# A change to a kernel

A Trainium2 kernel in Tile. Each change is traced through the code before it is run; then its result is given, and at the end why.

## The inputs

From the reference program:

~~~python
D_MODEL = 1024
BATCH = 1
SEQ = 128
DEPTH = 2
DEC_BATCH = 1
DEC_SEQ = 1024
PAST_LEN = 128
GRID_W = 64
D_FF = 4 * D_MODEL
EPS = 1e-6
D_RNN = D_MODEL // 2
RNN_BLOCKS = 8
RNN_BLOCK = D_RNN // RNN_BLOCKS
CONV_W = 4
LRU_C = 8.0
D_POOL = D_MODEL // 2
POOL_WINDOWS = (2, 4, 8, 16)
POOL_GROUP = D_POOL // len(POOL_WINDOWS)
N_HEADS = 16
QK_NOPE = 64
QK_ROPE = 32
V_HEAD = 64
Q_RANK = 384
KV_RANK = 256
ROPE_BASE = 10000.0
Q_BLOCK = 128
kernel_name = "hybrid_rglru_pool_mla_dit_step"
~~~

The reference program's inputs, by name, type and shape:

~~~text
x_prompt: float32 [1, 128, 1024]
x_sample: float32 [1, 1024, 1024]
state_l0_lru: float32 [1, 2, 512]
cache_l1_ckv: float32 [1, 128, 256]
cache_l1_kpe: float32 [1, 128, 32]
c: float32 [1, 1024]
c_ctx: float32 [1024]
l0_w_mod: float32 [1024, 6144]
l0_b_mod: float32 [6144]
l0_g_mix: float32 [1024]
l0_g_ffn: float32 [1024]
l0_w_in: float32 [1024, 1536]
l0_conv_w: float32 [4, 512]
l0_conv_b: float32 [512]
l0_lru_w_a: float32 [2, 8, 64, 64]
l0_lru_b_a: float32 [2, 512]
l0_lru_w_i: float32 [2, 8, 64, 64]
l0_lru_b_i: float32 [2, 512]
l0_lru_lam: float32 [2, 512]
l0_pool_w: float32 [4, 128, 128]
l0_pool_scale: float32 [512]
l0_w_out: float32 [1024, 1024]
l0_ffn_w1: float32 [1024, 4096]
l0_ffn_w2: float32 [4096, 1024]
l1_w_mod: float32 [1024, 6144]
l1_b_mod: float32 [6144]
l1_g_mix: float32 [1024]
l1_g_ffn: float32 [1024]
l1_w_in: float32 [1024, 672]
l1_g_q: float32 [384]
l1_w_qb: float32 [384, 1536]
l1_g_kv: float32 [256]
l1_w_kvb: float32 [256, 2048]
l1_w_out: float32 [1024, 1024]
l1_ffn_w1: float32 [1024, 4096]
l1_ffn_w2: float32 [4096, 1024]
g_final: float32 [1024]
~~~

## The kernel

This version passes the check below.

~~~python
import numpy as np
import concourse.bass as bass
import concourse.tile as tile
from concourse import mybir
from concourse.masks import make_identity
F32 = mybir.dt.float32
F32R = mybir.dt.float32r
AF = mybir.ActivationFunctionType
OP = mybir.AluOpType
AX = mybir.AxisListType
PSUM = bass.MemoryType.PSUM
DRAM = bass.MemoryType.DRAM
_E = mybir.EngineType
MANUAL = {_E.PE, _E.DVE}
P = 128
D = 1024
KT = D // P
NS = 1024
NP = 128
T = NS + NP
CH = 384
NC = T // CH
SPLIT = NS - 2 * CH
GAP = 8
TL = T + GAP
POFF = NS + GAP
LCH = [(0, 384), (384, 384), (768, 392)]
PADW = TL + 16
NK = T + NP
DFF = 4096
EPS = 1e-6
HEADS = 16
QR = 384
KVR = 256
SCALE = 96.0 ** -0.5
WINDOWS = (2, 4, 8, 16)
V_BMOD = [0, 48]
V_GMIX = [96, 112]
V_GFFN = [104, 120]
V_GFIN = 128
V_CW = 136
V_CB = 152
V_BA = 156
V_BI = 164
V_LAM = 172
V_PS = 180
V_H0 = 184
V_GQ = 192
V_GKV = 195
V_N = 200
SB, TB, GB, OB = 3, 3, 1, 1
ORDER = {"pe": "Q0 Q1 Q2 T0 T1 T2 P F", "act": "Y X H0 H1 E0 E1 E2 H2", "ve": "Y X M0 M1 M2 B L0 L1 L2"}
def body(tc, A, O):
    with tc.manual_schedule(engines={mybir.EngineType.PE}):
        emit(tc, A, O)
def emit(tc, A, O):
    nc = tc.nc
    act = nc.scalar.activation
    ve = nc.vector
    po = nc.gpsimd
    mm = nc.tensor.matmul
    def pool(name, bufs=1, side="left", space=None):
        kw = dict(name=name, bufs=bufs, reuse_waits="tile")
        if space is not None:
            kw["space"] = space
        if space != DRAM:
            kw["side"] = side
        else:
            kw.pop("reuse_waits")
        return tc.tile_pool(**kw)
    class Scope:
        def __init__(self, *a, **k):
            self.cm = pool(*a, **k)
            self.p = self.cm.__enter__()
            self.n = a[0]
            self.i = 0
        def t(self, shape, dt=F32, tag=None, bufs=None):
            self.i += 1
            nm = f"{self.n}_{tag or 't'}_{self.i}"
            kw = dict(name=nm)
            kw["tag"] = tag or nm
            if bufs is not None:
                kw["bufs"] = bufs
            return self.p.tile(list(shape), dt, **kw)
        def close(self):
            self.cm.__exit__(None, None, None)
    cs = Scope("const")
    dr = Scope("dram", space=DRAM)
    wp = Scope("w")
    state = dict(ps=Scope("ps", space=PSUM), wl=Scope("wl"))
    def bank():
        return state["ps"].t([P, 512], tag="b", bufs=8)
    cond = cs.t([P, KT, 2])
    nc.sync.dma_start(cond, A["cond"])
    vec = cs.t([P, V_N])
    nc.sync.dma_start(vec, A["vecs"])
    ident = cs.t([P, P])
    make_identity(nc, ident)
    ones = cs.t([P, P])
    ve.memset(ones, 1.0)
    epst = cs.t([P, 1])
    ve.memset(epst, EPS)
    edge = cs.t([P, 4, 16])
    gq = cs.t([P, 3])
    ve.tensor_scalar(gq, vec[:, V_GQ:V_GQ + 3], SCALE, None, op0=OP.mult)
    sil = cs.t([P, KT, 2])
    act(sil, cond, AF.Silu)
    mod = [cs.t([P, 48, 2]) for _ in range(2)]
    sc_mix = [cs.t([P, KT, 2]) for _ in range(2)]
    sc_ffn = [cs.t([P, KT, 2]) for _ in range(2)]
    def split(hi, lo, src, eng=ve):
        if eng is None:
            po.tensor_scalar(hi, src, 1.0, 0.0, op0=OP.mult, op1=OP.add)
            eng = po
        else:
            act(hi, src, AF.Copy)
        eng.tensor_tensor(lo, src, hi.bitcast(F32), op=OP.subtract)
    def mm3(out, wh, wl, hh, hl, start, stop):
        mm(out, wh, hh, start=start, stop=False)
        mm(out, wh, hl, start=False, stop=False)
        mm(out, wl, hh, start=False, stop=stop)
    def load(src, cols=1024, scope=None):
        raw = (scope or wp).t([P, 1024], tag="raw", bufs=8 if scope else 3)
        nc.sync.dma_start(raw[:, :cols], src)
        return raw[:, :cols]
    def parts(raw, scope=None, tag="hl", bufs=3, eng=ve):
        s = scope or state["wl"]
        cols = raw.shape[-1]
        h = s.t([P, cols], F32R, tag=tag + "h", bufs=bufs)
        l = s.t([P, cols], F32R, tag=tag + "l", bufs=bufs)
        split(h, l, raw, eng=eng)
        return h, l
    def unit(src, cols=1024, scope=None, tag="hl", bufs=3):
        return parts(load(src, cols), scope, tag, bufs)
    def mod_scale(l, which):
        o, g0, f0 = ((sc_mix, V_GMIX, 8), (sc_ffn, V_GFFN, 32))[which]
        g = vec[:, g0[l]:g0[l] + KT].unsqueeze(2).to_broadcast([P, KT, 2])
        ve.scalar_tensor_tensor(o[l], mod[l][:, f0:f0 + KT, :], 1.0, g, op0=OP.add, op1=OP.mult)
    def mod_steps(l, r, scope=None):
        pm = bank()
        ve.memset(pm, 0.0)
        for k in range(KT):
            raw = load(A[f"w_mod{l}"][k * P:(k + 1) * P, r * 1024:(r + 1) * 1024], scope=scope)
            for hf in range(2):
                g = 32 * (2 * (k % 2) + hf)
                mm(pm[g:g + 2, :], sil[:, k, :], raw[:, hf * 512:(hf + 1) * 512],
                   start=k < 2, stop=k >= KT - 2, tile_position=(0, g))
            yield
        row = (scope or wp).t([P, 512], tag="raw", bufs=8 if scope else 3)
        act(row, pm, AF.Copy)
        tp = bank()
        for b in range(4):
            nc.tensor.transpose(tp[:, b * P:(b + 1) * P], row[:, b * P:(b + 1) * P], ident)
        tv = tp.rearrange("p (b g s) -> p g b s", g=4, s=32)
        dst = mod[l][:, r * 8:(r + 1) * 8, :].rearrange("p (h b) q -> p h b q", h=2)
        bm = vec[:, V_BMOD[l] + r * 8:V_BMOD[l] + (r + 1) * 8].rearrange("p (h b) -> p h b", h=2)
        ve.tensor_tensor(dst, tv[:, 0:2, :, 0:2], bm.unsqueeze(3).to_broadcast([P, 2, 4, 2]), op=OP.add)
        ve.tensor_tensor(dst, tv[:, 2:4, :, 0:2], dst, op=OP.add)
        if r in (1, 4):
            mod_scale(l, r // 4)
        yield
    def mod_slow(l, r, s):
        acc = [s.t([P, CH], tag="acc", bufs=2) for _ in range(2)]
        for k in range(KT):
            raw = s.t([P, CH], tag="sq", bufs=2)
            nc.sync.dma_start(raw, A[f"w_mod{l}"][k * P:(k + 1) * P, r * CH:(r + 1) * CH])
            for q in range(2):
                if k == 0:
                    ve.tensor_scalar(acc[q], raw, sil[:, k, q:q + 1], None, op0=OP.mult)
                else:
                    ve.scalar_tensor_tensor(acc[q], raw, sil[:, k, q:q + 1], acc[q], op0=OP.mult, op1=OP.add)
        pm = bank()
        ve.memset(pm, 0.0)
        yield
        for q in range(2):
            mm(pm[32 * q:32 * q + 2, :CH], ones[:, 0:2], acc[q], start=True, stop=True, tile_position=(0, 32 * q))
        row = s.t([P, CH], tag="rs", bufs=2)
        act(row, pm[:, :CH], AF.Copy)
        yield
        tp = bank()
        for b in range(3):
            nc.tensor.transpose(tp[:, b * P:(b + 1) * P], row[:, b * P:(b + 1) * P], ident)
        tv = tp[:, :CH].rearrange("p (b g s) -> p b g s", g=4, s=32)
        bm = vec[:, V_BMOD[l] + r * 3:V_BMOD[l] + (r + 1) * 3]
        ve.tensor_tensor(mod[l][:, r * 3:(r + 1) * 3, :], tv[:, :, 0:2, 0], bm.unsqueeze(2).to_broadcast([P, 3, 2]),
                         op=OP.add)
    def run(*gens):
        for g in gens:
            for _ in g:
                pass
    def groups(c):
        if c < NC - 1:
            return [(0, CH, 0)]
        return [(0, SPLIT, 0), (SPLIT, CH, 1)]
    class Norm:
        def __init__(self, n, scope):
            self.n, self.s = n, scope
            self.acc, self.rs = {}, {}
        def square(self, c, x, eng=po, acc=None):
            if c not in self.acc:
                self.acc[c] = self.s.t([P, CH], tag="acc", bufs=2) if acc is None else acc
                act(self.acc[c], x, AF.Square)
            else:
                q = self.s.t([P, CH], tag="sq", bufs=2)
                act(q, x, AF.Square)
                eng.tensor_tensor(self.acc[c], self.acc[c], q, op=OP.add)
        def stat(self, c, then=None, inplace=False):
            yield 2.5
            a = self.acc.pop(c)
            b = bank()
            for j in range(CH // P):
                mm(b[:, j:j + 1], a[:, j * P:(j + 1) * P], ones[:, 0:1], start=True, stop=True)
            col = cs.t([P, 4], tag="col", bufs=2)[:, :CH // P]
            act(col, b[:, :CH // P], AF.Sqrt, bias=epst, scale=1.0 / self.n)
            ve.reciprocal(col, col)
            for j in range(CH // P):
                ve.tensor_scalar(a[:, j * P:(j + 1) * P], ident, col[:, j:j + 1], None, op0=OP.mult)
            yield 1.8
            b = bank()
            for j in range(CH // P):
                mm(b[:, j * P:(j + 1) * P], ones, a[:, j * P:(j + 1) * P], start=True, stop=True)
            self.rs[c] = a if inplace else self.s.t([P, CH], tag="rs", bufs=2)
            act(self.rs[c], b[:, :CH], AF.Copy)
            if then:
                then(c)
    def modulate(norm, x, c, hs, l, ffn, lo_eng=(po, ve), inplace=False):
        scl = (sc_ffn if ffn else sc_mix)[l]
        sh0 = 24 if ffn else 0
        hh, hl = hs[c]
        for k in range(KT):
            xn = x[c][:, k, :]
            if not inplace:
                xn = norm.s.t([P, CH], tag="xn", bufs=2)
                ve.tensor_tensor(xn, x[c][:, k, :], norm.rs[c], op=OP.mult)
            for a, b, g in groups(c):
                ve.tensor_scalar(xn[:, a:b], xn[:, a:b], scl[:, k, g:g + 1],
                                 mod[l][:, sh0 + k, g:g + 1], op0=OP.mult, op1=OP.add)
            split(hh[:, k, :], hl[:, k, :], xn, eng=lo_eng[k % len(lo_eng)])
    ahead = []
    def tick(us):
        for g in list(ahead):
            g[1] -= us
            if g[1] <= 0:
                g[1] = next(g[0], None)
                if g[1] is None:
                    ahead.remove(g)
    def begin(g):
        ahead.append([g, next(g)])
    class Tail:
        def __init__(self, norm, x, apply=None):
            self.norm, self.x, self.apply, self.due = norm, x, apply, []
        def after(self, c, m):
            self.norm.square(c, self.x[c][:, m, :])
            if m == KT - 1:
                begin(self.norm.stat(c, self.ready))
        def ready(self, c):
            if self.apply:
                self.apply(c)
            else:
                self.due.append(c)
    def accum(x, b, m, c, gate, gap=0):
        for a, e, g in groups(c):
            o = gap if g else 0
            xv = x[c][:, m, a:e]
            ve.scalar_tensor_tensor(xv, b[:, a + o:e + o], gate[:, m, g:g + 1], xv, op0=OP.mult, op1=OP.add)
    def project(u, hs, c):
        b = bank()
        wh, wl = u
        hh, hl = hs[c]
        for k in range(KT):
            mm3(b[:, :CH], wh[:, k * P:(k + 1) * P], wl[:, k * P:(k + 1) * P], hh[:, k, :], hl[:, k, :],
                k == 0, k == KT - 1)
        tick(3.9)
        return b
    def chunk_pairs(s, n):
        return [(s.t([P, KT, CH], F32R), s.t([P, KT, CH], F32R)) for _ in range(n)]
    ht = Scope("ht")
    hs = chunk_pairs(ht, NC)
    sg = Scope("gslot", side="right")
    gslot = lambda: sg.t([P, PADW], tag="g", bufs=4)
    ns = Scope("n0", side="right")
    xin = [ns.t([P, KT, CH]) for _ in range(NC)]
    nm = Norm(D, ns)
    def first_norm(c):
        for k in range(KT):
            nm.square(c, xin[c][:, k, :], eng=(ve, po)[k % 2])
        yield from nm.stat(c)
        for k in range(KT):
            ve.tensor_tensor(xin[c][:, k, :], xin[c][:, k, :], nm.rs[c], op=OP.mult)
    w0 = lambda m: unit(A["w_in0"][m])
    lam = vec[:, V_LAM:V_LAM + 8]
    kap = cs.t([P, 8])
    kap2 = cs.t([P, 8])
    lst = cs.t([P, 8])
    tl = cs.t([P, 4, 8])
    l0, l1, l2, l3 = (tl[:, j, :] for j in range(4))
    def decay():
        act(l0, lam, AF.Abs)
        act(l1, l0, AF.Tanh, scale=1.0 / 16)
        ve.tensor_scalar(l2, l1, 1.0, None, op0=OP.add)
        ve.reciprocal(l3, l2)
        ve.tensor_scalar(l2, l1, -1.0, 1.0, op0=OP.mult, op1=OP.add)
        ve.tensor_tensor(l0, l2, l3, op=OP.mult)
        for _ in range(3):
            ve.tensor_tensor(l0, l0, l0, op=OP.mult)
        ve.tensor_scalar(l1, l0, 2.0, None, op0=OP.add)
        ve.reciprocal(l2, l1)
        ve.tensor_tensor(l1, l0, l2, op=OP.mult)
        ve.tensor_tensor(l2, l1, l1, op=OP.mult)
        ve.memset(l3, 1.0 / 15)
        for j in (13, 11, 9, 7, 5, 3, 1):
            ve.tensor_tensor(l3, l3, l2, op=OP.mult)
            ve.tensor_scalar(l3, l3, 1.0 / j, None, op0=OP.add)
        ve.tensor_tensor(l3, l3, l1, op=OP.mult)
        ve.tensor_scalar(l2, lam, -1.0, 0.0, op0=OP.mult, op1=OP.max)
        ve.scalar_tensor_tensor(kap, l3, 2.0, l2, op0=OP.mult, op1=OP.add)
        ve.tensor_scalar(kap, kap, 4.0, None, op0=OP.mult)
        ve.tensor_scalar(kap2, kap, -2.0, None, op0=OP.mult)
    st = Scope("start", side="right")
    decay()
    with tc.manual_schedule(engines={mybir.EngineType.SP}):
        ms = mod_steps(0, 1, st)
        for _ in range(KT):
            next(ms)
        nc.sync.dma_start(xin[0], A["x"][0])
        run(ms)
        u3 = {3: w0(11)}
        ms = mod_steps(0, 0, st)
        nst = first_norm(0)
        for k in range(KT):
            next(ms)
            if k in (0, 1, 5):
                next(nst, None)
        nc.sync.dma_start(xin[1], A["x"][1])
        u3[2] = w0(10)
        u3[1] = w0(9)
        nc.sync.dma_start(xin[2], A["x"][2])
        nc.sync.dma_start(edge, A["edge"])
    run(nst)
    run(ms)
    st.close()
    modulate(nm, xin, 0, hs, 0, False, inplace=True)
    def evac(dst, off, b, c, f):
        act(dst[:, off + c * CH:off + c * CH + (CH if c < 2 else SPLIT)], b[:, :(CH if c < 2 else SPLIT)], f)
        if c == 2:
            act(dst[:, off + POFF:off + POFF + NP], b[:, SPLIT:CH], f)
    def pads(t, p0):
        po.memset(t[:, 0:p0], 0.0)
        po.memset(t[:, p0 + NS:p0 + POFF], 0.0)
        po.memset(t[:, p0 + TL:PADW], 0.0)
    pbs = {}
    for g in (3, 2, 1):
        pbs[g] = gslot()
        pads(pbs[g], 8)
    n1, n2 = first_norm(1), first_norm(2)
    def first_units(*cm):
        for c, m in cm:
            evac(pbs[m], 8, project(u3[m], hs, c), c, AF.Copy)
    next(n1)
    first_units((0, 3))
    next(n1)
    first_units((0, 2))
    run(n1)
    modulate(nm, xin, 1, hs, 0, False, inplace=True)
    next(n2)
    first_units((0, 1))
    next(n2)
    first_units((1, 3))
    run(n2)
    modulate(nm, xin, 2, hs, 0, False, inplace=True)
    ns.close()
    u = w0(8)
    first_units((1, 2), (1, 1), (2, 3), (2, 2), (2, 1))
    sr = Scope("ring", side="right")
    sl = Scope("slots", side="right")
    ring = lambda: sr.t([P, TL], tag="r", bufs=10)
    cslot = lambda: sl.t([P, PADW], tag="c", bufs=4)
    def conv(m, xr):
        xc = cslot()[:, :TL]
        ve.tensor_scalar(xc, xr[:, 0:TL], vec[:, V_CW + m:V_CW + m + 1], vec[:, V_CB + m:V_CB + m + 1],
                         op0=OP.mult, op1=OP.add)
        for k in range(1, 4):
            ve.scalar_tensor_tensor(xc, xr[:, k:k + TL], vec[:, V_CW + 4 * k + m:V_CW + 4 * k + m + 1], xc,
                                    op0=OP.mult, op1=OP.add)
        return xc
    def gates(m, xc):
        xh = sl.t([P, TL], F32R, tag="xh", bufs=1)
        xl = sl.t([P, TL], F32R, tag="xl", bufs=1)
        split(xh, xl, xc, eng=po)
        gh, gl = parts(load(A["w_gate"][m], 512), sl, "wg", 1)
        yield
        out = []
        for d in range(2):
            for g in range(2):
                wc = slice((2 * d + g) * P, (2 * d + g + 1) * P)
                bias = vec[:, (V_BA, V_BI)[g] + 4 * d + m:(V_BA, V_BI)[g] + 4 * d + m + 1]
                z = ring()
                for o, n in LCH:
                    b = bank()
                    mm3(b[:, :n], gh[:, wc], gl[:, wc], xh[:, o:o + n], xl[:, o:o + n], True, True)
                    act(z[:, o:o + n], b[:, :n], AF.Sigmoid, bias=bias)
                out.append(z)
        yield out
    hst = {}
    def lru(m, xc, z):
        R, I = [z[0], z[2]], [z[1], z[3]]
        S = [ring() for _ in range(2)]
        Q = [ring() for _ in range(2)]
        for d in range(2):
            act(S[d], R[d], AF.Tanh, scale=kap[:, 4 * d + m:4 * d + m + 1])
        for d in range(2):
            act(R[d], R[d], AF.Exp, scale=kap2[:, 4 * d + m:4 * d + m + 1])
        for d in range(2):
            po.tensor_scalar(R[d], R[d], 1.0, 1.0, op0=OP.mult, op1=OP.add)
            ve.scalar_tensor_tensor(Q[d], S[d], 1.0, R[d], op0=OP.add, op1=OP.mult)
            ve.scalar_tensor_tensor(R[d], Q[d], -4.0, R[d], op0=OP.add, op1=OP.mult)
            po.tensor_scalar(Q[d], R[d], -0.5, -1.0, op0=OP.mult, op1=OP.add)
            po.tensor_tensor(I[d], I[d], xc, op=OP.mult)
        for d in range(2):
            last = act(S[d], S[d], AF.Sqrt)
        for d in range(2):
            ve.scalar_tensor_tensor(S[d], S[d], -0.5, R[d], op0=OP.mult, op1=OP.mult)
            ve.tensor_tensor(I[d], S[d], I[d], op=OP.mult)
            h = R[d]
            for a, e, init in ((0, NS, vec[:, V_H0 + 4 * d + m:V_H0 + 4 * d + m + 1]), (POFF, TL, 0.0)):
                r = slice(a, e) if d == 0 else slice(e - 1, a - 1 if a else None, -1)
                ve.tensor_tensor_scan(h[:, r], Q[d][:, r], I[d][:, r], init, op0=OP.mult, op1=OP.add)
        ve.tensor_copy(lst[:, m:m + 1], R[0][:, TL - 1:TL])
        ve.tensor_copy(lst[:, 4 + m:5 + m], R[1][:, POFF:POFF + 1])
        for a, e in ((0, NS), (POFF, TL)):
            ve.tensor_tensor(xc[:, a:e], R[0][:, a:e], R[1][:, a:e], op=OP.add)
        hst[m] = xc
        return last
    def rnn_out(m, y):
        act(y[:, :TL], y[:, :TL], AF.Gelu_apprx_tanh)
        for a, e in ((0, NS), (POFF, TL)):
            ve.tensor_tensor(y[:, a:e], hst[m][:, a:e], y[:, a:e], op=OP.mult)
    def windows(g, pb):
        w = WINDOWS[g]
        tmp = [cslot(), cslot()]
        cur, k, n, i = pb, 1, PADW, 0
        while k < w:
            nx = tmp[i % 2]
            n -= k
            (po, ve)[i % 2].tensor_tensor(nx[:, :n], cur[:, :n], cur[:, k:k + n], op=OP.add)
            cur, k, i = nx, 2 * k, i + 1
        s0 = 8 - w // 2
        for off, j in ((0, 0), (POFF, 0), (NS - 8, 8), (TL - 8, 8)):
            e = cur[:, s0 + off:s0 + off + 8]
            po.tensor_tensor(e, e, edge[:, g, j:j + 8], op=OP.mult)
        d = tmp[i % 2][:, :TL]
        ve.scalar_tensor_tensor(d, cur[:, s0:s0 + TL], 1.0 / w, pb[:, 8:8 + TL], op0=OP.mult, op1=OP.subtract)
        dh = sl.t([P, TL], F32R, tag="xh", bufs=1)
        dl = sl.t([P, TL], F32R, tag="xl", bufs=1)
        split(dh, dl, d, eng=po)
        yield
        for o, n in LCH:
            b = bank()
            mm3(b[:, :n], pw[0][:, g * P:(g + 1) * P], pw[1][:, g * P:(g + 1) * P],
                dh[:, o:o + n], dl[:, o:o + n], True, True)
            act(pb[:, o:o + n], b[:, :n], AF.Copy, scale=vec[:, V_PS + g:V_PS + g + 1])
        nc.sync.dma_start(pd[g][:, :NS], pb[:, :NS])
        nc.sync.dma_start(pd[g][:, NS:], pb[:, POFF:TL])
        yield
    mods = iter([s for r in (2, 3, 4, 5) for s in [(r, i) for i in range(KT + 1)]])
    mgen = {}
    def mod_bg(n):
        for _ in range(n):
            s = next(mods, None)
            if s is not None:
                if s[0] not in mgen:
                    mgen[s[0]] = mod_steps(0, s[0])
                next(mgen[s[0]])
    pd = dr.t([4, P, T])
    pw = parts(load(A["w_pool"], 512), sl, "wg", 1)
    wnd = {g: windows(g, pbs[g]) for g in (3, 2, 1)}
    next(wnd[3])
    ys, xr, xcs, gl_ = {}, {}, {}, {}
    def gate_products(m):
        return lru(m, xcs[m], next(gl_[m]))
    def hook(w, c):
        nonlocal last
        if c:
            mod_bg(2)
        if w == 8 and c == 2:
            wnd[0] = windows(0, pbs[0])
        at = {(8, 1): 3, (0, 0): 2, (0, 2): 1, (1, 1): 0}.get((w, c))
        if at is not None:
            next(wnd[at])
            if at:
                next(wnd[at - 1])
        if w < 4 and c == 2:
            xcs[w] = conv(w, xr[w])
        g = {(2, 0): (None, 0), (2, 2): (0, 1), (3, 2): (1, 2), (4, 2): (2, 3), (5, 2): (3, None)}.get((w, c))
        if g:
            if g[0] is not None:
                last = gate_products(g[0])
            if g[1] is not None:
                gl_[g[1]] = gates(g[1], xcs[g[1]])
                next(gl_[g[1]])
    last = None
    order = (8, 0, 1, 2, 3, 4, 5, 6, 7)
    for i, w in enumerate(order):
        if i + 1 < len(order):
            un = w0(order[i + 1])
        else:
            us0 = [unit(A["l0_w_out"][k * P:(k + 1) * P, :]) for k in (4, 5)]
        if w == 8:
            dst, off = pbs.setdefault(0, gslot()), 8
        elif w < 4:
            dst, off = xr.setdefault(w, gslot()), 2
        else:
            dst, off = ys.setdefault(w - 4, gslot()), 0
        if off:
            pads(dst, off)
        else:
            po.memset(dst[:, NS:POFF], 0.0)
        for c in range(NC):
            evac(dst, off, project(u, hs, c), c, AF.Copy)
            hook(w, c)
        u = un
    with tc.issue_after(last.ins if hasattr(last, "ins") else last):
        for m in range(4):
            rnn_out(m, ys[m])
    mod_bg(99)
    sl.close()
    sr.close()
    ht.close()
    sw = Scope("wo", side="right")
    pair = lambda: (sw.t([P, D], F32R), sw.t([P, D], F32R))
    far = [pair() for _ in range(3)]
    late = [pair() for _ in range(2)]
    xs_ = Scope("x")
    x = [xs_.t([P, KT, CH]) for _ in range(NC)]
    nsc = Scope("nt")
    nm = Norm(D, nsc)
    tail = Tail(nm, x)
    def out_proj(rounds, gate, scope, tail, between):
        for r, (ks, weights, source) in enumerate(rounds):
            us = weights()
            yt = {}
            for c in range(NC):
                for k in ks:
                    yh = scope.t([P, CH], F32R, tag="yh", bufs=8)
                    yl = scope.t([P, CH], F32R, tag="yl", bufs=8)
                    for a, e, src in source(k, c):
                        split(yh[:, a:e], yl[:, a:e], src, eng=(po, ve)[k % 2])
                    yt[k] = (yh, yl)
                between(r, c)
                for m in range(KT):
                    b = bank()
                    for j, k in enumerate(ks):
                        mm3(b[:, :CH], us[j][0][:, m * P:(m + 1) * P], us[j][1][:, m * P:(m + 1) * P],
                            *yt[k], j == 0, j == len(ks) - 1)
                    tick(2.0)
                    accum(x, b, m, c, gate)
                    if r == len(rounds) - 1:
                        tail.after(c, m)
    def into(t, src):
        raw = load(src)
        split(t[0], t[1], raw)
        return t
    h0 = Scope("ht0a")
    hs = chunk_pairs(h0, 1)
    bs = Scope("mix")
    def pooled(k, c):
        t = nsc.t([P, CH], tag=("xn", "sq")[k % 2], bufs=2)
        nc.sync.dma_start(t, pd[k - 4][:, c * CH:(c + 1) * CH])
        return [(0, CH, t)]
    def recurrent(k, c):
        return [(a, e, ys[k][:, c * CH + a + g * GAP:c * CH + e + g * GAP]) for a, e, g in groups(c)]
    wo = lambda k: A["l0_w_out"][k * P:(k + 1) * P, :]
    def load_x(r, c):
        if r == 0:
            for j in range(2):
                nc.sync.dma_start(x[c][:, 4 * j:4 * j + 4, :], A["x"][c][:, 4 * j:4 * j + 4, :])
        elif c == 0:
            nc.sync.dma_start(O["lru"], lst)
    out_proj([((4, 5, 6, 7), lambda: us0 + [into(late[j], wo(6 + j)) for j in range(2)], pooled),
              ((0, 1, 2, 3), lambda: [into(far[j], wo(j)) for j in range(3)] + [unit(wo(3))], recurrent)],
             mod[0][:, 16:24, :], bs, tail, load_x)
    bs.close()
    sw.close()
    sg.close()
    def ffn(l, x, hs, tail, slow):
        fs = Scope(f"ffn{l}")
        fw = Scope(f"fw{l}", side="right")
        gate = mod[l][:, 40:48, :]
        nf = DFF // 256
        sg = None
        def up(c, w1):
            r = fs.t([P, 2, CH], tag="r", bufs=2)
            for j in range(2):
                b = project(w1[j], hs, c)
                act(r[:, j, :], b[:, :CH], AF.Relu)
            ah = fs.t([P, 2, CH], F32R, tag="ah", bufs=3)
            al = fs.t([P, 2, CH], F32R, tag="al", bufs=3)
            act(ah, r, AF.Square)
            po.tensor_tensor(r, r, r, op=OP.mult)
            ve.tensor_tensor(al, r, ah.bitcast(F32), op=OP.subtract)
            if sg:
                next(sg, None)
            return ah, al
        def down(c, w2, a, last):
            for m in range(KT):
                b = bank()
                for j in range(2):
                    mm3(b[:, :CH], w2[j][0][:, m * P:(m + 1) * P], w2[j][1][:, m * P:(m + 1) * P],
                        a[0][:, j, :], a[1][:, j, :], j == 0, j == 1)
                tick(1.0)
                accum(x, b, m, c, gate)
                if last:
                    tail.after(c, m)
        for f in range(nf):
            w1 = [unit(A[f"ffn1_{l}"][2 * f + j], scope=fw, tag="w1", bufs=3) for j in range(2)]
            w2 = [unit(A[f"l{l}_ffn_w2"][(2 * f + j) * P:(2 * f + j + 1) * P, :]) for j in range(2)]
            last = f == nf - 1
            a = {}
            for c in range(NC):
                a[c] = up(c, w1)
                if last and c:
                    down(c - 1, w2, a[c - 1], True)
            if sg:
                run(sg)
                sg = None
            if slow and not last:
                sg = slow(f)
                next(sg)
            for c in range(NC - 1 if last else 0, NC):
                down(c, w2, a[c], last)
        fw.close()
        fs.close()
    def enter_ffn(l, tail, hs):
        ap = lambda c: modulate(tail.norm, x, c, hs, l, True)
        for c in tail.due:
            ap(c)
        tail.apply = ap
    ht = Scope("ht1")
    hs += chunk_pairs(ht, 2)
    enter_ffn(0, tail, hs)
    xd = dr.t([NC, P, KT, CH])
    od = dr.t([D, T])
    rld = dr.t([HEADS, T])
    def spill(c):
        modulate(nm, x, c, hs, 1, False)
        nc.sync.dma_start(xd[c], x[c])
    def slow(f):
        for r in ([0, 1] if f == 0 else [f + 1]):
            yield from mod_slow(1, r, nsc)
            if r in (5, 13):
                mod_scale(1, r // 13)
    tail1 = Tail(nm, x, spill)
    ffn(0, x, hs, tail1, slow)
    kv = Scope("kv", side="right")
    cvh = kv.t([P, 2, NK], F32R)
    cvl = kv.t([P, 2, NK], F32R)
    ld = Scope("l1", side="right")
    cqr = ld.t([P, 3, T])
    kpr = ld.t([P, T])[64:128]
    cvr = ld.t([P, 2, NK])
    nc.sync.dma_start(cvr[:, :, NS:NS + NP], A["cckv"])
    split(cvh[:, :, NS:NS + NP], cvl[:, :, NS:NS + NP], cvr[:, :, NS:NS + NP])
    nkv = Norm(KVR, nsc)
    nq = Norm(QR, nsc)
    def kv_pieces(c):
        return [(0, CH, c * CH)] if c < 2 else [(0, SPLIT, 2 * CH), (SPLIT, CH, T)]
    def kv_apply(c):
        for a, e, o in kv_pieces(c):
            for k in range(2):
                v = cvr[:, k, o:o + e - a]
                ve.scalar_tensor_tensor(v, v, vec[:, V_GKV + k:V_GKV + k + 1], nkv.rs[c][:, a:e],
                                        op0=OP.mult, op1=OP.mult)
                split(cvh[:, k, o:o + e - a], cvl[:, k, o:o + e - a], v, eng=po)
    def q_scaled(c):
        for k in range(3):
            v = cqr[:, k, c * CH:(c + 1) * CH]
            ve.scalar_tensor_tensor(v, v, gq[:, k:k + 1], nq.rs[c], op0=OP.mult, op1=OP.mult)
    qacc = first_kv = first_q = None
    for m0 in (0, 3):
        us = [unit(A["w_in1"][m0 + j]) for j in range(3)]
        for c in range(NC):
            cols = slice(c * CH, (c + 1) * CH)
            for j in range(3):
                b = project(us[j], hs, c)
                if m0 == 0 and j == 0:
                    act(kpr[:, cols], b[:64, :CH], AF.Copy)
                elif m0 == 0:
                    for a, e, o in kv_pieces(c):
                        act(cvr[:, j - 1, o:o + e - a], b[:, a:e], AF.Copy)
                    nkv.square(c, cvr[:, j - 1, c * CH:(c + 1) * CH] if c < 2 else b[:, :CH])
                else:
                    act(cqr[:, j, cols], b[:, :CH], AF.Copy)
                    if c == 2 and j == 0:
                        first_kv = load(A["w_kvb"][0])
                        first_q = load(A["w_qb"][0], 768)
                        qacc = wp.t([P, 1024], tag="raw", bufs=3)[:, :CH]
                    nq.square(c, cqr[:, j, cols], acc=qacc)
            begin(nkv.stat(c, kv_apply) if m0 == 0 else nq.stat(c, q_scaled, inplace=c == 2))
    nc.sync.dma_start(O["ckv"], cvr[:, :, T:NK])
    nc.sync.dma_start(O["kpe"], kpr[:32, NS:T])
    ht.close()
    h0.close()
    nsc.close()
    xs_.close()
    state["wl"].close()
    ab = Scope("att")
    cqh = ab.t([P, 3, T], F32R)
    cql = ab.t([P, 3, T], F32R)
    wkv, wq, vraw, vt, qt = {}, {}, {}, {}, {}
    def kv_weights(g, raw, eng):
        wkv[g] = parts(raw, ab, "wkv", 1, eng)
    def q_weights(g, raw, eng):
        wq[g] = parts(raw, ab, "wq", 1, eng)
    kv_weights(0, first_kv, ve)
    q_weights(0, first_q, ve)
    state["g"] = bank
    def v_proj(q4, t):
        wh, wl = wkv[q4]
        if t == 0:
            vraw[q4] = ab.t([P, NK // P, 256], tag="vr", bufs=1)
        b = state["g"]()
        for i in range(2):
            ts_ = slice((2 * t + i) * P, (2 * t + i + 1) * P)
            for k in range(2):
                vs = slice(k * 512 + 256, k * 512 + 512)
                mm3(b[:, i * 256:(i + 1) * 256], cvh[:, k, ts_], cvl[:, k, ts_], wh[:, vs], wl[:, vs],
                    k == 0, k == 1)
        yield
        act(vraw[q4][:, 2 * t:2 * t + 2, :], b.rearrange("p (a b) -> p a b", a=2), AF.Copy)
    def v_split(h):
        src = vraw[h // 4][:, :, (h % 4) * 64:(h % 4 + 1) * 64]
        vt[h] = aw.t([P, NK // P, P], F32R, tag="v", bufs=2)
        po.tensor_scalar(vt[h][:, :, 0:64], src, 1.0, 0.0, op0=OP.mult, op1=OP.add)
        po.tensor_tensor(vt[h][:, :, 64:128], src, vt[h][:, :, 0:64].bitcast(F32), op=OP.subtract)
    def k_proj(p2, c, eng=None):
        wh, wl = wkv[p2 // 2]
        pr = 2 * (p2 % 2)
        o = slice(c * 256, (c + 1) * 256)
        b = state["g"]()
        for k in range(2):
            ws = slice(k * 512 + (p2 % 2) * P, k * 512 + (p2 % 2) * P + P)
            mm3(b[:, :256], wh[:, ws], wl[:, ws], cvh[:, k, o], cvl[:, k, o], k == 0, k == 1)
        yield
        half = [b[64 * i:64 * i + 64, :256] for i in range(2)]
        if eng is None:
            raw = aw.t([64, 2, 256], tag="qf", bufs=1)
            for i in range(2):
                act(raw[:, i, :], half[i], AF.Copy)
            half = [raw[:, i, :] for i in range(2)]
        for i in range(2):
            kh, kl = (t[0:64, o] for t in kt_[pr + i])
            split(kh, kl, half[i], eng=eng)
    def q_proj(h, c):
        wh, wl = wq[h // 2]
        b = state["g"]()
        for k in range(3):
            ws = slice(k * 256 + (h % 2) * P, k * 256 + (h % 2) * P + P)
            mm3(b[:, :CH], wh[:, ws], wl[:, ws], cqh[:, k, c * CH:(c + 1) * CH], cql[:, k, c * CH:(c + 1) * CH],
                k == 0, k == 2)
        yield
        qf = aw.t([P, CH], tag="qf", bufs=1)
        ve.tensor_tensor(qf, b[:, :CH], tab[:, c * CH:(c + 1) * CH], op=OP.mult)
        qh = aw.t([P, CH], F32R, tag="qh", bufs=4)
        ql = aw.t([P, CH], F32R, tag="ql", bufs=4)
        split(qh, ql, qf, eng=po)
        qt[h, c] = (qh, ql)
    SCH = [(0, CH, CH), (CH, CH, CH), (2 * CH, CH, CH)]
    class Block:
        def __init__(self, h, blk):
            self.h, self.blk = h, blk
            self.chunks = SCH if blk < 8 else [(NS, 256, P)]
            self.n = len(self.chunks)
            self.nks = (3, 3, 3) if blk < 8 else (1,)
            self.mx = aw.t([P, 4], tag="mx", bufs=4)
            self.sc, self.pt, self.tp = {}, {}, {}
        def score(self, i):
            o, w, u = self.chunks[i]
            q = qt[self.h, self.blk // 3]
            kk = kt_[(self.h // 2 % 2) * 2 + self.h % 2]
            qs = slice(self.blk % 3 * P, (self.blk % 3 + 1) * P)
            b = sbank("s", SB)
            mm3(b[:, :w], q[0][:, qs], q[1][:, qs], kk[0][:, o:o + w], kk[1][:, o:o + w], True, True)
            self.sc[i] = (b[:, w - u:w], u)
        def top(self, i):
            ve.tensor_reduce(self.mx[:, i:i + 1], self.sc[i][0], axis=AX.X, op=OP.max)
        def bias(self):
            self.nb = aw.t([P, 1], tag="nb", bufs=4)
            ve.tensor_reduce(self.nb, self.mx[:, 0:self.n], axis=AX.X, op=OP.max, negate=True)
        def exp(self, i):
            if i < self.n:
                v, w = self.sc[i]
                self.pt[i] = aw.t([P, CH], tag="p", bufs=5)
                act(self.pt[i][:, :w], v, AF.Exp, bias=self.nb,
                    accum_out=lsum[:, self.h, self.blk, i:i + 1])
        def transpose(self, g):
            nk = self.nks[g]
            b = sbank("t", TB)
            for i in range(nk):
                nc.tensor.transpose(b[:, i * P:(i + 1) * P], self.pt[g][:, i * P:(i + 1) * P], ident)
            self.tp[g] = b[:, :nk * P].rearrange("p (a q) -> p a q", a=nk)
        def high(self, g, hi, j):
            act(hi[g][:, :self.nks[g], j * P:(j + 1) * P], self.tp[g], AF.Copy)
        def rest(self, g, hi, lo, j):
            s_ = (slice(None), slice(0, self.nks[g]), slice(j * P, (j + 1) * P))
            ve.tensor_tensor(lo[g][s_], self.tp[g], hi[g][s_].bitcast(F32), op=OP.subtract)
    def pv(h, nk, hi, lo, q0, n):
        v = vt[h]
        b = sbank("o", OB)
        def half(part):
            for k in range(nk):
                kt = k if nk > 1 else 9
                mm(b[:, :n], v[:, kt, :], part[k // 3][:, k % 3, :n],
                   start=part is hi and k == 0, stop=part is lo and k == nk - 1)
        half(hi)
        if nk > 1:
            yield
        half(lo)
        yield
        t2 = aw.t([64, 256], tag="o2", bufs=1)
        act(t2[:, :n], b[64:128, :n], AF.Copy)
        o = aw.t([64, 256], tag="o", bufs=2)
        ve.tensor_tensor(o[:, :n], b[0:64, :n], t2[:, :n], op=OP.add)
        nc.sync.dma_start(od[h * 64:(h + 1) * 64, q0:q0 + n], o[:, :n])
    aw = None
    v0 = [v_proj(0, t) for t in range(NK // P // 2)]
    run(*v0[:2])
    tick(2.6)
    tab = ab.t([P, T])
    nc.sync.dma_start(tab, A["rope"])
    lsum = ab.t([P, HEADS, 9, 3])
    po.memset(lsum, 0.0)
    kt_ = [(ab.t([P, NK], F32R), ab.t([P, NK], F32R)) for _ in range(4)]
    n2 = Scope("n2", side="right")
    kp = n2.t([P, NK])[64:128]
    kq = n2.t([P, NS])[64:128]
    ks = n2.t([P, NS])[64:128]
    ve.tensor_tensor(kq, kpr[:, :NS], tab[64:128, :NS], op=OP.mult)
    for r in (0, 32):
        act(ks[r:r + 32], kq[32 - r:64 - r], AF.Copy)
        nc.sync.dma_start(kp[r:r + 32, NS:NS + NP], A["ckpe"])
        ve.tensor_copy(kp[r:r + 32, T:NK], kpr[:32, NS:T])
    ve.tensor_tensor(kp[:, :NS], kq, ks, op=OP.add)
    split(kt_[0][0][64:128, :], kt_[0][1][64:128, :], kp)
    def rope_rows(j):
        for i in range(2):
            po.tensor_scalar(kt_[j][i][64:128, :], kt_[0][i][64:128, :].bitcast(F32), 1.0, 0.0, op0=OP.mult, op1=OP.add)
    def split_q(c):
        cols = slice(c * CH, (c + 1) * CH)
        for k in range(3):
            split(cqh[:, k, cols], cql[:, k, cols], cqr[:, k, cols], eng=(po, ve)[k % 2])
    split_q(0)
    split_q(1)
    run(*v0[2:4])
    while ahead:
        tick(2.6)
    split_q(2)
    run(v0[4])
    n2.close()
    ld.close()
    aw = Scope("aw")
    run(*[k_proj(0, c, ve) for c in range(NK // 256)])
    run(*[q_proj(0, c) for c in range(NC)])
    v_split(0)
    state["ps"].close()
    pS = Scope("pS", space=PSUM)
    def sbank(tag, bufs):
        return pS.t([P, 512], tag=tag, bufs=bufs)
    state["g"] = lambda: sbank("g", GB)
    def row_sums(k):
        lt = aw.t([P, 18], tag="lt", bufs=2)
        ve.tensor_reduce(lt.rearrange("p (h b) -> p h b", h=2), lsum[:, 2 * k:2 * k + 2], axis=AX.X, op=OP.add)
        ve.reciprocal(lt, lt)
        yield
        b = state["g"]()
        nc.tensor.transpose(b[:18, :P], lt, ident)
        yield
        lrow = aw.t([18, P], tag="lr", bufs=2)
        act(lrow, b[:18, :P], AF.Copy)
        nc.sync.dma_start(rld[2 * k:2 * k + 2, :].rearrange("h (b q) -> (h b) q", q=P), lrow)
    def plan():
        at = {}
        for h in range(1, HEADS):
            at[h - 1, 7] = (q_proj, h, 1)
            at[h - 1, 8] = (q_proj, h, 2)
            at[h - 1, 3 if h % 2 == 0 else 1] = (q_proj, h, 0)
        for p2 in range(1, HEADS // 2):
            h = 2 * p2 - 2
            ks = ((h, 0), (h, 2), (h, 3), (h, 5), (h + 1, 0)) if p2 % 2 == 0 else (
                (h, 2), (h, 4), (h + 1, 1), (h + 1, 2), (h + 1, 5))
            for c, s in enumerate(ks):
                at[s] = (k_proj, p2, c)
            if p2 % 2 == 0:
                for t, s in enumerate(((h, 4), (h, 6), (h + 1, 1), (h + 1, 2), (h + 1, 6))):
                    at[s] = (v_proj, p2 // 2, t)
        return at
    def merge(ops, deps):
        seqs = [[t for t in o.split() if t in ops] for o in ORDER.values()]
        done = set()
        while any(seqs):
            for q in seqs:
                t = q[0] if q else None
                if t and all(t not in o[1:] for o in seqs) and all(d in done or d not in ops for d in deps.get(t, ())):
                    ops[t]()
                    done.add(t)
                    for o in seqs:
                        if o and o[0] == t:
                            o.pop(0)
                    break
            else:
                raise AssertionError(seqs)
    def attention():
        steps = [(h, blk) for h in range(HEADS) for blk in range(9)]
        at = plan()
        cur = Block(0, 0)
        for g in range(3):
            cur.score(g)
            cur.top(g)
        cur.bias()
        for g in range(3):
            cur.exp(g)
        half, out, evac_ = [], [], []
        carry = {}
        rk = rq = rs = None
        deps = {"B": ("M0", "M1", "M2"), "F": ("X",), "P": ("Y",)}
        for g in range(3):
            deps[f"k{g}"] = (f"j{g}",)
            deps[f"T{g}"] = (f"k{g}",)
            deps.update({f"H{g}": (f"T{g}",), f"L{g}": (f"H{g}",), f"M{g}": (f"Q{g}",), f"E{g}": ("B",)})
        for i, (h, blk) in enumerate(steps):
            if blk == 0 and h % 4 == 1 and h + 3 < HEADS:
                rk = load(A["w_kvb"][(h + 3) // 4])
            if blk == 0 and h % 2 == 0 and h + 2 < HEADS:
                rq = load(A["w_qb"][(h + 2) // 2], 768)
            nxt = Block(*steps[i + 1]) if i + 1 < len(steps) else None
            if blk == 8 or blk % 2 == 0:
                hi = [aw.t([P, 3, 256], F32R, tag="ph", bufs=6) for _ in cur.nks]
                lo = [aw.t([P, 3, 256], F32R, tag="pl", bufs=6) for _ in cur.nks]
            j = blk % 2 if blk < 8 else 0
            fill = None
            if (h, blk) in at:
                f, x0, x1 = at[h, blk]
                fill = f(x0, x1)
            if h % 2 and h > 1 and blk in (3, 4):
                if blk == 3:
                    rs = row_sums(h // 2 - 1)
                    next(rs)
                else:
                    assert fill is None
                    fill = rs
            ops = {}
            for g in range(len(cur.nks)):
                ops[f"T{g}"] = lambda g=g: cur.transpose(g)
                ops[f"H{g}"] = lambda g=g, c=cur, hi=hi, j=j: c.high(g, hi, j)
                ops[f"L{g}"] = lambda g=g, c=cur, hi=hi, lo=lo, j=j: c.rest(g, hi, lo, j)
            if nxt:
                for g in range(nxt.n):
                    ops[f"Q{g}"] = lambda g=g: nxt.score(g)
                    ops[f"M{g}"] = lambda g=g: nxt.top(g)
                    ops[f"E{g}"] = lambda g=g: nxt.exp(g)
                ops["B"] = nxt.bias
            if evac_:
                ops["X"] = lambda q=evac_: run(*q)
            if out:
                ops["Y"] = lambda q=out: run(*q)
            evac_, out = [], []
            if half:
                kind, gen = half.pop(0)
                ops["P"] = lambda: next(gen)
                if kind:
                    out.append(gen)
            if fill:
                ops["F"] = lambda: next(fill)
                evac_.append(fill)
            if blk == 8:
                half.append((1, pv(h, 1, hi, lo, NS, P)))
            elif blk % 2:
                g_ = pv(h, 9, hi, lo, (blk - 1) * P, 256)
                half += [(0, g_), (1, g_)]
            ops.update(carry)
            carry = {}
            for g in range(3):
                for a_, b_ in (("L", "k"), ("H", "j")):
                    if any(f"{b_}{g}" in o for o in ORDER.values()) and f"{a_}{g}" in ops:
                        carry[f"{b_}{g}"] = ops.pop(f"{a_}{g}")
            merge(ops, deps)
            if i in (1, 3, 5):
                rope_rows((i + 1) // 2)
            if h + 1 < HEADS and blk == (7 if h % 4 == 3 else 3):
                v_split(h + 1)
            if blk == 7 and rk is not None:
                kv_weights((h + 3) // 4, rk, None)
                rk = None
            if blk == 8 and rq is not None:
                q_weights((h + 2) // 2, rq, None)
                rq = None
            cur = nxt
        for g_ in sorted(carry):
            carry[g_]()
        run(*out)
        for kind, g_ in half:
            next(g_)
            if kind:
                run(g_)
    with tc.manual_schedule(engines=MANUAL):
        attention()
    run(row_sums(HEADS // 2 - 1))
    pS.close()
    aw.close()
    ab.close()
    kv.close()
    state["ps"] = Scope("ps2", space=PSUM)
    state["wl"] = Scope("wl2")
    xs_ = Scope("x2")
    x = [xs_.t([P, KT, CH]) for _ in range(NC)]
    nsc = Scope("nt2")
    nm = Norm(D, nsc)
    tail = Tail(nm, x)
    sw = Scope("wo1", side="right")
    early = [pair() for _ in range(2)]
    far = [pair() for _ in range(3)]
    of = Scope("of", side="right")
    h0 = Scope("ht2a")
    hs = chunk_pairs(h0, 1)
    bs = Scope("mix1")
    wo = lambda k: A["l1_w_out"][k * P:(k + 1) * P, :]
    def heads(k, c):
        cols = slice(c * CH, (c + 1) * CH)
        f = of.t([P, CH], tag="of", bufs=4)
        nc.sync.dma_start(f, od[k * P:(k + 1) * P, cols])
        rl = of.t([P, CH], tag="rl", bufs=4)
        for j in range(2):
            nc.sync.dma_start(rl[64 * j:64 * j + 64, :], rld[2 * k + j:2 * k + j + 1, cols].to_broadcast([64, CH]))
        ve.tensor_tensor(f, f, rl, op=OP.mult)
        return [(0, CH, f)]
    def load_x(r, c):
        if r == 0:
            nc.sync.dma_start(x[c], xd[c])
    out_proj([((0, 1, 2, 3), lambda: [into(early[j], wo(j)) for j in range(2)] + [unit(wo(k)) for k in (2, 3)], heads),
              ((4, 5, 6, 7), lambda: [into(far[j], wo(4 + j)) for j in range(3)] + [unit(wo(7))], heads)],
             mod[1][:, 16:24, :], bs, tail, load_x)
    bs.close()
    of.close()
    sw.close()
    ht = Scope("ht2")
    hs += chunk_pairs(ht, 2)
    enter_ffn(1, tail, hs)
    def final(c):
        for k in range(KT):
            ve.scalar_tensor_tensor(x[c][:, k, :], x[c][:, k, :], vec[:, V_GFIN + k:V_GFIN + k + 1], nm.rs[c],
                                    op0=OP.mult, op1=OP.mult)
            if k % 4 == 3:
                nc.sync.dma_start(O["y"][c][:, k - 3:k + 1, :], x[c][:, k - 3:k + 1, :])
    end = Tail(nm, x, final)
    ffn(1, x, hs, end, None)
    while ahead:
        tick(9)
    ht.close()
    h0.close()
    nsc.close()
    xs_.close()
    state["wl"].close()
    state["ps"].close()
    wp.close()
    dr.close()
    cs.close()
def _cols(v):
    return np.asarray(v).reshape(-1, P).T
def _units(w):
    k, m = w.shape
    return np.ascontiguousarray(w.reshape(k // P, P, m // P, P).transpose(2, 1, 0, 3).reshape(m // P, P, -1))
def layout(i):
    f = np.float32
    i = {k: np.asarray(v) for k, v in i.items()}
    A = {}
    xx = np.concatenate([i["x_sample"][0], i["x_prompt"][0]], 0)
    A["x"] = np.ascontiguousarray(xx.T.reshape(KT, P, NC, CH).transpose(2, 1, 0, 3))
    A["cond"] = np.ascontiguousarray(
        np.stack([i["c"][0].reshape(KT, P).T, i["c_ctx"].reshape(KT, P).T], -1))
    v = np.zeros((P, V_N), f)
    def put(o, a):
        a = _cols(a)
        v[:, o:o + a.shape[1]] = a
    for l in range(2):
        put(V_BMOD[l], i[f"l{l}_b_mod"])
        put(V_GMIX[l], i[f"l{l}_g_mix"])
        put(V_GFFN[l], i[f"l{l}_g_ffn"])
        A[f"w_mod{l}"] = i[f"l{l}_w_mod"]
        A[f"ffn1_{l}"] = _units(i[f"l{l}_ffn_w1"])
        A[f"l{l}_ffn_w2"] = i[f"l{l}_ffn_w2"]
        A[f"l{l}_w_out"] = i[f"l{l}_w_out"]
    put(V_GFIN, i["g_final"])
    put(V_CW, i["l0_conv_w"])
    put(V_CB, i["l0_conv_b"])
    put(V_BA, i["l0_lru_b_a"])
    put(V_BI, i["l0_lru_b_i"])
    put(V_LAM, i["l0_lru_lam"])
    put(V_PS, i["l0_pool_scale"])
    put(V_H0, i["state_l0_lru"][0])
    put(V_GQ, i["l1_g_q"])
    put(V_GKV, i["l1_g_kv"])
    A["vecs"] = v
    e = np.ones((4, 16), f)
    for g, w in enumerate(WINDOWS):
        left, right = w // 2, w - 1 - w // 2
        for t in range(8):
            e[g, t] = f(w) / f(min(t, left) + 1 + right)
            e[g, 8 + t] = f(w) / f(left + 1 + min(7 - t, right))
    A["edge"] = np.ascontiguousarray(np.broadcast_to(e, (P, 4, 16)))
    A["w_in0"] = _units(i["l0_w_in"])
    wg = np.zeros((4, P, 4, P), f)
    for m in range(4):
        for d in range(2):
            for g, nm in enumerate(("l0_lru_w_a", "l0_lru_w_i")):
                for b in range(2):
                    wg[m, 64 * b:64 * b + 64, 2 * d + g, 64 * b:64 * b + 64] = i[nm][d, 2 * m + b]
    A["w_gate"] = wg.reshape(4, P, 512)
    A["w_pool"] = np.ascontiguousarray(i["l0_pool_w"].transpose(1, 0, 2).reshape(P, 512))
    swap = np.array([r + 8 if r % 16 < 8 else r - 8 for r in range(32)])
    w = i["l1_w_in"]
    kpe = w[:, QR + KVR:]
    A["w_in1"] = _units(np.concatenate(
        [kpe, kpe[:, swap], np.zeros((D, 64), f), w[:, QR:QR + KVR], w[:, :QR]], 1))
    wq = i["l1_w_qb"].reshape(QR, HEADS, 96)
    nope, pe = wq[..., :64], wq[..., 64:]
    parts = []
    for h in range(HEADS):
        parts.append(np.concatenate([nope[:, h], pe[:, h], pe[:, h][:, swap]], 1))
    wq = np.stack(parts, 1).reshape(3, P, HEADS // 2, 256)
    A["w_qb"] = np.ascontiguousarray(wq.transpose(2, 1, 0, 3).reshape(HEADS // 2, P, 768))
    wk = i["l1_w_kvb"].reshape(2, P, 4, 4, 2, 64)
    A["w_kvb"] = np.ascontiguousarray(wk.transpose(2, 1, 0, 4, 3, 5).reshape(4, P, 1024))
    A["cckv"] = np.ascontiguousarray(i["cache_l1_ckv"][0].T.reshape(2, P, NP).transpose(1, 0, 2))
    A["ckpe"] = np.ascontiguousarray(i["cache_l1_kpe"][0].T)
    inv = (f(10000.0) ** (-np.arange(0, 16, 2, dtype=f) / f(16))).astype(f)
    t = np.arange(NS)
    ang = [(t // 64).astype(f)[:, None] * inv, (t % 64).astype(f)[:, None] * inv]
    cos = np.ones((32, T), f)
    sin = np.zeros((32, T), f)
    for r in range(32):
        a = ang[r // 16][:, r % 8]
        cos[r, :NS] = np.cos(a)
        sin[r, :NS] = np.sin(a) * (f(-1) if r % 16 < 8 else f(1))
    one = np.ones((64, T), f)
    A["rope"] = np.concatenate([one, cos, sin])
    return A
OUTS = {"y": (NC, P, KT, CH), "lru": (P, 8), "ckv": (P, 2, NP), "kpe": (32, NP)}
def unlayout(r):
    y = np.asarray(r["y"]).transpose(2, 1, 0, 3).reshape(D, T).T
    lru = np.asarray(r["lru"]).T.reshape(1, 2, 512)
    ckv = np.asarray(r["ckv"]).transpose(2, 1, 0).reshape(1, NP, KVR)
    kpe = np.asarray(r["kpe"]).T[None]
    c = np.ascontiguousarray
    return c(y[None, NS:]), c(y[None, :NS]), c(lru), c(ckv), c(kpe)
def kernel(**inputs):
    import concourse.bacc as bacc
    from concourse.bass_utils import run_bass_kernel_spmd
    nc = bacc.Bacc("TRN2", target_bir_lowering=False, num_devices=1)
    arrays = {k: np.ascontiguousarray(v) for k, v in layout(inputs).items()}
    A = {k: nc.dram_tensor("in_" + k, v.shape, mybir.dt.from_np(v.dtype), kind="ExternalInput").ap()
         for k, v in arrays.items()}
    O = {k: nc.dram_tensor("out_" + k, s, F32, kind="ExternalOutput").ap() for k, s in OUTS.items()}
    with tile.TileContext(nc, schedule_with_timeline_sim=True) as tc:
        body(tc, A, O)
    r = run_bass_kernel_spmd(nc, [{"in_" + k: v for k, v in arrays.items()}], core_ids=[0])
    return unlayout({k: r.results[0]["out_" + k] for k in OUTS})
~~~

## The check

Each version is built for the chip and then run in the instruction-level simulator with its race detector on. The run must end, and the outputs must be finite and agree with the reference within bounds. A version can fail by a data race, a semaphore race, a deadlock, NaN or inf, wrong values, a read of memory that it has not written, or a refusal by the build. The simulator fills memory that was never written with NaN and refuses most reads of bytes that still belong to an earlier tile. Tile gives a tile its slot at its first write; tiles of one tag take their slots in the order in which the code first writes them, while other ready work may be reordered; a deadlock over slots is found when the kernel is built.

## Change 1, to the kernel above

~~~diff
--- before.py
+++ after.py
@@ -535,6 +535,9 @@
     nsc = Scope("nt")
     nm = Norm(D, nsc)
     tail = Tail(nm, x)
+    first = []
+    def ffn_up(l, f, **kw):
+        return [unit(A[f"ffn1_{l}"][2 * f + j], **kw) for j in range(2)]
     def out_proj(rounds, gate, scope, tail, between):
         for r, (ks, weights, source) in enumerate(rounds):
             us = weights()
@@ -576,6 +579,8 @@
                 nc.sync.dma_start(x[c][:, 4 * j:4 * j + 4, :], A["x"][c][:, 4 * j:4 * j + 4, :])
         elif c == 0:
             nc.sync.dma_start(O["lru"], lst)
+        elif c == 1:
+            first.extend(ffn_up(0, 0))
     out_proj([((4, 5, 6, 7), lambda: us0 + [into(late[j], wo(6 + j)) for j in range(2)], pooled),
               ((0, 1, 2, 3), lambda: [into(far[j], wo(j)) for j in range(3)] + [unit(wo(3))], recurrent)],
              mod[0][:, 16:24, :], bs, tail, load_x)
@@ -612,21 +617,21 @@
                 if last:
                     tail.after(c, m)
         for f in range(nf):
-            w1 = [unit(A[f"ffn1_{l}"][2 * f + j], scope=fw, tag="w1", bufs=3) for j in range(2)]
+            w1 = ffn_up(l, f, scope=fw, tag="w1", bufs=3) if f else [first.pop(0) for _ in range(2)]
             w2 = [unit(A[f"l{l}_ffn_w2"][(2 * f + j) * P:(2 * f + j + 1) * P, :]) for j in range(2)]
             last = f == nf - 1
             a = {}
             for c in range(NC):
                 a[c] = up(c, w1)
-                if last and c:
-                    down(c - 1, w2, a[c - 1], True)
+                if c and (last or f == 0):
+                    down(c - 1, w2, a[c - 1], last)
             if sg:
                 run(sg)
                 sg = None
             if slow and not last:
                 sg = slow(f)
                 next(sg)
-            for c in range(NC - 1 if last else 0, NC):
+            for c in range(NC - 1 if last or f == 0 else 0, NC):
                 down(c, w2, a[c], last)
         fw.close()
         fs.close()
@@ -1035,6 +1040,8 @@
     def load_x(r, c):
         if r == 0:
             nc.sync.dma_start(x[c], xd[c])
+        elif c == 1:
+            first.extend(ffn_up(1, 0))
     out_proj([((0, 1, 2, 3), lambda: [into(early[j], wo(j)) for j in range(2)] + [unit(wo(k)) for k in (2, 3)], heads),
               ((4, 5, 6, 7), lambda: [into(far[j], wo(4 + j)) for j in range(3)] + [unit(wo(7))], heads)],
              mod[1][:, 16:24, :], bs, tail, load_x)
~~~

### Trace

1. Hunks in order.
   - Hunk 1 adds a Python list `first` and a helper `ffn_up(l, f, **kw)`. With no keywords the helper calls `unit(src)`, whose raw tile comes from `wp` tag `raw` (3 slots) and whose halves come from `state["wl"]` tags `hlh`/`hll` (3 slots each).
   - Hunk 2 makes layer 0's `load_x` call `first.extend(ffn_up(0, 0))` at r=1, c=1.
   - Hunk 3, in `ffn`, takes `w1` for f=0 from `first` and for other f from `fw` tags `w1h`/`w1l`. It runs `down(c - 1, ...)` inside the `up` loop for f=0 as well as for the last f, and trims the closing `down` loop to chunk 2 for f=0.
   - Hunk 4 makes layer 1's `load_x` call `first.extend(ffn_up(1, 0))` at r=1, c=1.

2. Names. Is `first` bound before it is read? `first = []` stands in `emit` before `out_proj` is called, and `load_x` and `ffn` close over it without rebinding it. Two units are appended per layer and `first.pop(0) for _ in range(2)` removes two at f=0, so layer 1 begins with an empty list. The condition `c and (last or f == 0)` reads `last`, which is set before the loop. The names hold.

3. Arguments of the early units. `A["ffn1_0"][0]` and `[1]` are [128, 1024] slices, and `load` takes 1024 columns. `parts` makes [128, 1024] F32R halves, the shape that `project` slices as `wh[:, k * P:(k + 1) * P]` for k to 7. This is the same shape that the `fw` version made, and `split` uses ACT and DVE on SBUF. The operands are legal.

4. Does the early pair find slots in layer 0? First writes of tag `hlh` from `us0` onward go in this order: `us0[0]` (k=4), `us0[1]` (k=5), then in round 1 `unit(wo(3))`, then the pair W1a and W1b. The `late` and `far` weights live in `sw` and use no `hl` slot. W1a and W1b need the two slots of `us0`, whose last readers are the matmuls of round 0, chunk 2. Those come earlier in the code than the call at r=1, c=1. `wo(3)` keeps the third slot until round 1, chunk 2. The request is therefore satisfiable, since nothing that round 1 needs waits for W1a or W1b.

5. Raw slots. The `raw` tile of each unit is read only by its `split`, which ends with the `hll` write. W1a's raw can be freed once W1a has a slot, so three `raw` slots suffice for the pair. `w2` raws queue behind them in the same tag.

6. Next, `ffn` layer 0 at f=0. `w2 = [unit(A[f"l{l}_ffn_w2"]...) for j in range(2)]` makes W2a and W2b, also in tags `hlh`/`hll`. W2a takes the slot of `wo(3)`, free after round 1. The three slots now hold W1a, W1b and W2a. Which slot does W2b get? It must wait until one of those three tiles has had its last reader:
   - W1a: `project(w1[0], hs, c)` in `up(2, w1)`, the third trip.
   - W1b: `project(w1[1], hs, 2)`, also in `up(2)`.
   - W2a: `w2[0]` in `down(2, ...)`.

7. Order of the code at f=0 after the change, by hand. c=0: `up(0)`, and the test `c and ...` is false. c=1: `up(1)`, then `down(0, w2, a[0], False)`. c=2: `up(2)`, then `down(1)`. Then `range(NC - 1, NC)` gives `down(2)`. Inside `down(0)`, m=0, the loop `for j in range(2)` issues `mm3` with `w2[0]` and then with `w2[1][0][:, 0:128]`, which is W2b.

8. So the matmul of `down(0)` at m=0, j=1 reads W2b, and W2b cannot be written before a matmul of `up(2)` has read W1a or W1b for the last time. Could TensorE run `up(2)` ahead of `down(0)`? `body` wraps the whole of `emit` in `tc.manual_schedule(engines={mybir.EngineType.PE})`, so TensorE's instructions keep the order in which the code writes them, and `down(0)` precedes `up(2)`. The Trainium skill's TensorE page says that only LDWEIGHTS are pulled ahead, while MATMULs start and complete in program order, so the hardware does not rescue it either.

9. The cycle, closed: `down(0)` on TensorE waits for the ACT `split` write of W2b. That write waits for a slot of tag `hlh`. The slot waits for `up(2)` on TensorE. `up(2)` stands behind `down(0)`. Does tile order offer a way out, with W2b placed before W1b? No: first writes within a tag follow the code order, and W1a and W1b were written earlier and are needed already by `up(0)`.

10. Was the three-slot count safe before? There W1 lived in `fw` tag `w1` (3 slots), so `hl` held only `wo(3)`, W2a and W2b. In the old order for f=0 all three `up` calls came ahead of any `down`. In the last f, where `down(c - 1)` is interleaved, `w1` is still in `fw`. The two parts of the change fail only together: the early pair alone would make W2b wait for `up(2)`, which would precede `down(0)`.

11. Other resources at f=0. `ah`/`al` have 3 slots for chunks 0 to 2, and fewer are live at once under interleaving. `r` has 2 and is consumed inside `up`. PSUM tag `b` has 8 slots, each evacuated by `accum` or `act`. `sg` is None throughout f=0's loop, so `if sg: next(sg, None)` is skipped, and `slow(0)` starts after the interleaved part as a new `sg`. The new `accum` order adds chunk 0 before `up(2)`, and `up(2)` reads `hs[2]`, not `x`. These places are sound.

12. Layer 1 repeats the pattern in pool `wl2`: `unit(wo(2))`, `unit(wo(3))`, `unit(wo(7))`, then W1a and W1b in the slots of the first two, W2a in the slot of `wo(7)`, and W2b with none until `up(2)`. The same cycle would arise there, later in the code.

13. Space: the change adds no pool or tag, and `w1h`/`w1l` keep 3 slots. There is no growth to add up.

14. Weighing. No unordered access or unwritten read appears, because Tile orders the slot reuse; that same ordering is what cannot be met. The layer 0 cycle over tags `hlh`/`hll` at f=0 does not depend on timing, because every one of the three slots is held by a tile whose last reader follows `down(0)` in fixed TensorE order. The forecast is that the build, while placing slots, reports a deadlock at W2b in layer 0's first FFN step.

Verdict before the run: it deadlocks (chance of passing: 3 in 100).

### Result

The version deadlocked.

~~~text
DeadlockException: Deadlock detected!
Tile wl_hlh_37_3408 (needed by I-3410, InstActivation from kernel.py::116) is waiting for a slot of tag 'hlh' of pool 'wl' (bufs=3); all of that tag's slots are held by wl_hlh_31_2957, wl_hlh_33_2963, wl_hlh_35_3402.
Tile w_raw_70_4374 (needed by I-4375, InstDMACopy from kernel.py::124) is waiting for a slot of tag 'raw' of pool 'w' (bufs=3); all of that tag's slots are held by w_raw_65_3406, w_raw_68_3898, w_raw_69_3904.
Tile nt_sq_79_4045 (needed by I-4046, InstDMACopy from kernel.py::166) is waiting for a slot of tag 'sq' of pool 'nt' (bufs=2); all of that tag's slots are held by nt_sq_77_4037, nt_sq_78_4041.
Tile nt_acc_75_4035 (needed by I-4039, InstTensorScalarPtr from kernel.py::169) is waiting for a slot of tag 'acc' of pool 'nt' (bufs=2); all of that tag's slots are held by nt_acc_64_3778, nt_acc_65_3779.
If the tiles on a line above must be live at the same time, raise bufs= for their tag or give some of them another tag.
  line 1169, in kernel: with tile.TileContext(nc, schedule_with_timeline_sim=True) as tc:
~~~

## Trying a fix

Steps 6 to 9 found it: wl_hlh_37_3408 is W2b; holders wl_hlh_31_2957 and wl_hlh_33_2963 are W1a and W1b, wl_hlh_35_3402 is W2a. W2b needs another slot before down(0). Tag w1 of fw has three idle at f=0; using one keeps both the early pair and the interleaving.

~~~diff
--- before.py
+++ after.py
@@ -619,5 +619,6 @@
         for f in range(nf):
             w1 = ffn_up(l, f, scope=fw, tag="w1", bufs=3) if f else [first.pop(0) for _ in range(2)]
-            w2 = [unit(A[f"l{l}_ffn_w2"][(2 * f + j) * P:(2 * f + j + 1) * P, :]) for j in range(2)]
+            w2 = [unit(A[f"l{l}_ffn_w2"][(2 * f + j) * P:(2 * f + j + 1) * P, :],
+                       **(dict(scope=fw, tag="w1", bufs=3) if f == 0 and j else {})) for j in range(2)]
             last = f == nf - 1
             a = {}
~~~

W2b now takes a w1 slot, so down(0) no longer waits for up(2), in either layer. The f=1 pair takes the other two w1 slots; the next w1 request waits only for f=0's down(2), which precedes it. Shapes and buffer counts match existing tags, so no space is added. The remaining risk is a wait hidden by the first deadlock, around slow(0) now starting before down(2); its tiles appear free in time, so a pass is likely. Chance of passing: 88 in 100.

The patched version passed the check.

The run confirms that placing W2b in the idle tag `w1` of `fw` lets both layers build and pass; the patched version was not run on a chip. The patch cures the fault, adds no order on TensorE and keeps both the early pair and the interleaving. It gives up a free `w1` slot: the first `w1` unit of f=2 now waits for `down(2)` of f=0. Layer 1 uses the same line, so no other place needs mending.

## Why change 1 failed

Rule: a slot is freed only after its tile's last reader, so a tile that an instruction reads cannot take a slot whose last reader stands behind that instruction on an engine with a fixed order. It comes from Tile's behaviour, applied to the code.

Before the change, `w1` lived in `fw` tag `w1`, and f=0 ran every `up` before any `down`.

On a chip. The build stops while the instructions are being ordered, so no program exists and nothing reaches a chip.

The trace in hindsight. The forecast was right. Steps 6 to 9 decided it, and they hold. The result agrees with step 8's answer about running `up(2)` ahead, and with step 14's forecast of where the build stops. Step 12's repeat in pool `wl2` was not reached in the failing version; the patched version covers it through the same `ffn` line and passes.

To carry over. When a change moves tiles into a shared tag or reorders their readers on an engine with a fixed order, list the tiles that hold the tag's slots at the first reader of each new tile, find each holder's last reader in the fixed engine order, and compare the count with `bufs`.
